# A change to a kernel

A Trainium2 kernel in raw Bass for eight cores. Each change is traced through the code before it is run; then its result is given, and at the end why.

## The inputs

From the reference program:

~~~python
D_MODEL = 2048
BATCH = 4
SEQ = 4096
DEPTH = 1
PLE_DIM = 256
D_FF = 4 * D_MODEL
EPS = 1e-6
GLA_HEADS = 4
GLA_KEY_W = D_MODEL // 4
GLA_VAL_W = D_MODEL // 2
GLA_DK = GLA_KEY_W // GLA_HEADS
GLA_DV = GLA_VAL_W // GLA_HEADS
GATE_RANK = 16
GATE_TAU = 16.0
CHUNK = 64
SB_W = D_MODEL // 2
SB_DH = 128
SB_HEADS = SB_W // SB_DH
SB_BLOCK = 128
IN_SPLITS = (GLA_KEY_W, GLA_KEY_W, GLA_VAL_W, GATE_RANK, GLA_VAL_W,
             SB_W, SB_W, SB_W, D_MODEL, D_MODEL)
IN_W = sum(IN_SPLITS)
kernel_name = "hybrid_gla_stickbreaking_gated_block"
def setup_inputs(seed: int = 0) -> dict:
    key = jax.random.key(seed)
    ks = jax.random.split(key, 20)
    def w(k, shape, fan_in):
        return jax.random.normal(k, shape, jnp.float32) * (fan_in ** -0.5)
    def gain(k, n):
        return 1.0 + 0.02 * jax.random.normal(k, (DEPTH, n), jnp.float32)
    return {
        "x": jax.random.normal(ks[0], (BATCH, SEQ, D_MODEL), jnp.float32),
        "p": jax.random.normal(ks[1], (DEPTH, BATCH, SEQ, PLE_DIM), jnp.float32),
        "norm_mix_pre": gain(ks[2], D_MODEL),
        "norm_mix_post": gain(ks[3], D_MODEL),
        "w_in": w(ks[4], (DEPTH, D_MODEL, IN_W), D_MODEL),
        "w_gate_up": w(ks[5], (DEPTH, GATE_RANK, GLA_KEY_W), GATE_RANK),
        "b_gate": 0.1 * jax.random.normal(ks[6], (DEPTH, GLA_KEY_W), jnp.float32),
        "gla_norm": gain(ks[7], GLA_DV),
        "w_branch_gla": w(ks[8], (DEPTH, GLA_VAL_W, D_MODEL), GLA_VAL_W),
        "w_branch_sb": w(ks[9], (DEPTH, SB_W, D_MODEL), SB_W),
        "w_out": w(ks[10], (DEPTH, D_MODEL, D_MODEL), D_MODEL),
        "norm_mlp_pre": gain(ks[11], D_MODEL),
        "norm_mlp_post": gain(ks[12], D_MODEL),
        "w_mlp_up": w(ks[13], (DEPTH, D_MODEL, D_FF), D_MODEL),
        "w_mlp_down": w(ks[14], (DEPTH, D_FF, D_MODEL), D_FF),
        "norm_ple": gain(ks[15], D_MODEL),
        "w_ple_gate": w(ks[16], (DEPTH, D_MODEL, D_MODEL), D_MODEL),
        "w_ple_proj": w(ks[17], (DEPTH, PLE_DIM, D_MODEL), PLE_DIM),
    }
~~~

## The kernel

This version passes the check below. Parts that the changes do not touch are left out, as marked.

~~~python
import numpy as np
import concourse.bass as bass
import concourse.mybir as mybir
from concourse.bass_utils import run_bass_kernel_spmd
from contextlib import ExitStack
from dataclasses import dataclass
F32 = mybir.dt.float32
BF16 = mybir.dt.bfloat16
AF = mybir.ActivationFunctionType
ALU = mybir.AluOpType
EPS = 1e-6
NSLOT = 5
SCALE = float(128 ** -0.5)
G_PRE, G_POST, G_MPRE, G_MPOST, G_PLE, G_GLA = 0, 16, 32, 48, 64, 80
NA = 24
class Marks:
    def __init__(self, nc, es, table):
        self.nc = nc
        self.es = es
        self.table = table
        self.made = {}
        self.handles = {}
        self.count = {}
    def handle(self, sem):
        if sem not in self.handles:
            self.handles[sem] = self.es.enter_context(self.nc.semaphore(sem))
        return self.handles[sem]
    def tick(self, sem, *events, by=1):
        self.count[sem] = self.count.get(sem, 0) + by
        for ev in events:
            self.made[ev] = (sem, self.count[sem])
        return self.handle(sem), by
    def at(self, *event):
        if self.table is None:
            return None, 0
        return self.table[event]
class Engine:
    def __init__(self, e, marks):
        self.e = e
        self.marks = marks
        self.seen = {}
    def wait_ge(self, sem, val):
        if sem is None or self.seen.get(sem, 0) >= val:
            return
        self.seen[sem] = val
        self.e.wait_ge(self.marks.handle(sem), val)
@dataclass
class Chunk:
    kind: str
    J: int
    t: int
    c: int
    bank: tuple = None
    pans: tuple = ()
    ends: tuple = ()
    q: int = 0
    atoms: int = 4
    alt: int = 0
@dataclass
class Item:
    op: str
    u: float = 0.0
    J: int = 0
    t: int = 0
    c: int = 0
    a: int = 0
    x: object = None
    bank: tuple = None
    rest: bool = False
class Banks:
    def __init__(self):
        self.uses = [0] * 8
        self.turn = [0] * 8
        self.n = 0
        self.held = set()
    def take(self, pool):
        b = min((b for b in pool if b not in self.held), key=lambda b: self.turn[b])
        self.uses[b] += 1
        self.touch(b)
        return b, self.uses[b]
    def touch(self, b):
        self.n += 1
        self.turn[b] = self.n
def spread(base, pieces, lo=0.0, hi=1.0):
    total = sum(i.u for i in base if not i.rest)
    n = len(pieces)
    due = [(lo + (hi - lo) * (k + 0.5) / n) * total for k in range(n)]
    left = list(pieces)
    near, till = [], 99
    for it in reversed(base):
        till = 0 if it.rest else till + 1
        near.append(till)
    near.reverse()
    out, done, k = [], 0.0, 0
    opened = set()
    held = False
    for it, till in zip(base, near):
        ending = 0 < till <= 8
        if ending:
            mine = []
            for q, p in zip([None] + left, left):
                if p.op in ("uu", "av", "otr") and p.x["g"] in opened or p.op == "kvload" and q in mine:
                    mine.append(p)
            if mine and (till % 3 == 2 or till == 1):
                for p in mine if till == 1 else mine[:1]:
                    out.append(p)
                    left.remove(p)
                    k += 1
        held = it.rest or held and not (it.op == "mm" and it.x.kind != "pp")
        while left and due[k] <= done and not held and not ending:
            p = left.pop(0)
            if p.op == "qk":
                opened.add(p.x["g"])
            out.append(p)
            k += 1
        out.append(it)
        if not it.rest:
            done += it.u
    out.extend(left)
    return out
def with_middles(base):
    out, late = [], []
    for it in base:
        out.append(it)
        if it.op == "mm":
            late = [(n - 1, m) for n, m in late]
            while late and late[0][0] <= 0:
                out.append(late.pop(0)[1])
        if (it.op == "mm" and it.a == it.x.atoms - 1 or it.op == "evac") and it.x.kind in ("go", "ga", "gb", "pg"):
            if it.x.kind == "go":
                late.append((2, Item("mid", 0, it.J, it.t, it.x.c, x=it.x)))
                late.append((4, Item("end", 0, it.J, it.t, it.x.c, x=it.x)))
                late.sort(key=lambda p: p[0])
            else:
                late.append((0 if it.op == "evac" else 2, Item("mid", 0, it.J, it.t, it.x.c, x=it.x)))
                late.sort(key=lambda p: p[0])
                if it.op == "evac":
                    out.append(late.pop(0)[1])
    return out + [m for n, m in late]
class Plan:
    def __init__(self):
        self.panels = []
        self.steps = []
        self.loads = []
        self.items = []
    def dense(self, kind, J, t, c, pans=(), q=0, atoms=4, u=16.0):
        x = Chunk(kind, J, t, c, pans=tuple(pans), q=q, atoms=atoms)
        return [Item("mm", u / atoms, J, t, c, a, x) for a in range(atoms)]
    def prep(self, J, t):
        return [Item("xprep", 0, J, t, f) for f in range(8)] + [Item("rstd_x", 6.0, J, t)]
    def two(self, kind, name, g, J, t, **kw):
        p = (name, g)
        return self.dense(kind, J, t, 2 * (g % 8 if name in ("up", "dn") else g), pans=(p,), **kw) + self.dense(kind, J, t, 2 * (g % 8 if name in ("up", "dn") else g) + 1, pans=(p,), **kw)
    def tm_half(self, kind, name, half, J, t):
        out = []
        for blk in range(4):
            out.extend(self.dense(kind, J, t, 4 * half + blk, pans=((name, 2 * half), (name, 2 * half + 1))))
        return out
    def proj_head(self, J, t):
        own = t == 1
        L = []
        L += self.dense("glr", J, t, 0)
        L += self.tm_half("gv", "gv", 0, J, t)
        for blk in range(4):
            L += self.dense("logit", J, t, blk, atoms=1, u=4.0)
        L += self.tm_half("gv", "gv", 1, J, t)
        if own:
            for g in range(4):
                L += self.two("go", "go", g, J, t)
        for g in range(2):
            for hh in range(2):
                L += self.dense("bt", J, t, 2 * g + hh, atoms=1, u=4.0)
            L += self.two("gk", "gk", g, J, t)
            if own:
                L += self.two("gq", "gq", g, J, t)
        for blk in range(4):
            L += self.dense("ktr", J, t, blk, atoms=1, u=1.0)
        return L
    def proj_tail(self, J, t):
        L = []
        for g in range(4):
            L += self.two("sk", "sk", g, J, t)
        for half in range(2):
            L += self.tm_half("sv", "sv", half, J, t)
        if t == 1:
            for g in range(4):
                L += self.two("sq", "sq", g, J, t)
        return L
    def gla(self, J):
        L = []
        for m in range(8):
            if m % 2 == 1:
                ob = {}
                L.append(Item("gla_sc", 1.0, J, 1, m))
                for b2 in range(2):
                    L.append(Item("gla_o", 2.0, J, 1, m, b2, x=ob))
                L.append(Item("gla_ss", 2.0, J, 1, m, x=ob))
            for b2 in range(2):
                L.append(Item("gla_kv", 1.0, J, m % 2, m, b2))
        return L
    def att(self, J):
        steps = []
        for h in range(8):
            blocks = [(Jk, m8) for Jk in range(J, -1, -1) for m8 in range(7, -1, -1)]
            for n, (Jk, m8) in enumerate(blocks):
                if m8 == 7:
                    self.loads.append((J, h, Jk))
                s = dict(g=len(self.steps), J=J, h=h, n=n, t=m8 % 2, bi=m8 // 2, load=len(self.loads) - 1, first=n == 0, last=n == len(blocks) - 1,
                         qlo=128 * (m8 // 2) if Jk == J else 0, masked=Jk == J and m8 % 2 == 1, m8=m8)
                self.steps.append(s)
                steps.append(s)
        l0 = steps[0]["load"]
        l1 = steps[-1]["load"]
        L = []
        n = len(steps)
        for i in range(n + 2):
            if i < n:
                L.append(Item("qk", 1.0, J, x=steps[i]))
            if 1 <= i <= n:
                L.append(Item("uu", 1.0, J, x=steps[i - 1]))
            if i >= 3 and steps[i - 3]["last"]:
                L.append(Item("otr", 1.0, J, x=steps[i - 3]))
            if i >= 2:
                s = steps[i - 2]
                L.append(Item("av", 1.0, J, x=s))
                if s["m8"] == 0 and s["load"] + 2 <= l1:
                    L.append(Item("kvload", 0, J, c=s["load"] + 2))
        L.append(Item("otr", 1.0, J, x=steps[-1]))
        first = [Item("kvload", 0, J, c=l0)]
        if l1 > l0:
            first.append(Item("kvload", 0, J, c=l0 + 1))
        return first, L
    def norm(self, J, which, att):
        L = [Item("rstd", 4.0, J, which, 0, rest=True)]
        name = "up" if which == 0 else "pg"
        order = (3, 4, 2, 1) if att else (2, 1, 3, 4, 5)
        held = [Chunk(name, J, 1, n, pans=((name, n // 2),)) for n in range(len(order))]
        group = dict(order=order, held=held, sb=5 if att else 6)
        for c in range(16):
            L.append(Item("nchunk", len(held), J, which, c, x=group, rest=True))
            if c % 2 == 0 and c:
                L.append(Item("npair", 4.0, J, which, c // 2 - 1, x=group, rest=True))
        L.append(Item("npair", 4.0, J, which, 7, x=group, rest=True))
        L.append(Item("nrstd", 0, J, which, x=group, rest=True))
        return L, [Item("evac", 0, J, 1, x.c, x=x) for x in held]
    def dense_stage(self, J, att):
        L = []
        for fp in range(8):
            L += self.two("ga", "ga", fp, J, 1)
            L += self.two("gb", "gb", fp, J, 1)
            L += self.two("brg", "br", fp, J, 1, atoms=2, u=8.0)
            L += self.two("brs", "br", fp, J, 1, atoms=2, u=8.0)
        L.append(Item("xqload", 0, J))
        for fp in range(8):
            L += self.two("out", "out", fp, J, 1)
        N, evacs = self.norm(J, 0, att)
        L += N + evacs
        h = len(evacs)
        for q in range(4):
            for fp in range(8):
                L += [i for i in self.two("up", "up", 8 * q + fp, J, 1, q=q) if q or i.c >= h]
                if q == 3 and fp == 3:
                    L.append(Item("hload", 0, J))
            for fp in range(8):
                if q == 3 and 1 <= fp <= 3:
                    L.append(Item("hload", 0, J, a=fp))
                L += self.two("dn", "dn", 8 * q + fp, J, 1, q=q)
        L.append(Item("hload2", 0, J))
        N, evacs = self.norm(J, 1, att)
        L += N
        h = len(evacs)
        tail = []
        tail += evacs[:4]
        done = 0
        for c in range(h, 16):
            chunk = [it for it in self.two("pg", "pg", c // 2, J, 1) if it.c == c]
            if c == h:
                tail += chunk[:3]
            while done < (2 if c == h else 0):
                tail += self.dense("pp", J, 1, done, atoms=1, u=2.0)
                done += 1
            tail += evacs[4:] + chunk[3:] if c == h else chunk
            while done <= c - (3 if c == h else 2):
                tail += self.dense("pp", J, 1, done, atoms=1, u=2.0)
                done += 1
        for c in range(done, 16):
            tail += self.dense("pp", J, 1, c, atoms=1, u=2.0)
        return L, tail
    def order(self):
        A = [Item("setup")]
        A += self.prep(0, 0)[:8]
        for J in range(4):
            D = []
            if J >= 2:
                D, tail = self.dense_stage(J - 2, True)
                D += spread(tail, self.prep(J, 0), 0.0, 1.0)
            N = self.proj_head(J, 0) + self.proj_tail(J, 0)
            if J == 0:
                N = N[:4] + self.prep(0, 0)[8:] + N[4:]
            D += spread(N, self.prep(J, 1), 0.1, 0.95)
            if J >= 1:
                D = spread(D, pieces, 0.015 if J >= 2 else 0.0, 0.98)
            A += D
            A += self.proj_head(J, 1)
            T = spread(self.proj_tail(J, 1), self.gla(J), 0.0, 0.95)
            if J == 0:
                T = spread(T, self.prep(1, 0), 0.0, 0.95)
            first, pieces = self.att(J)
            A += T + first
            A.append(Item("decs", 0, J))
        D, tail = self.dense_stage(2, True)
        A += spread(D + tail, pieces, 0.015, 0.98)
        D, tail = self.dense_stage(3, False)
        A += D + tail
        self.items = with_middles(A)
    def place(self):
        B = Banks()
        nx = nev = 0
        where = {}
        last_of = {}
        for n, it in enumerate(self.items):
            x = it.x
            if it.op == "mm" and it.a == 0:
                x.bank = B.take((0, 1, 2))
                x.ends = []
            if it.op == "nchunk" and it.c == 0:
                for b, ch in zip(x["order"], x["held"]):
                    B.uses[b] += 1
                    B.held.add(b)
                    ch.bank = (b, B.uses[b])
                    ch.ends = []
                B.uses[x["sb"]] += 1
                B.held.add(x["sb"])
                x["bank"] = (x["sb"], B.uses[x["sb"]])
            if it.op == "nrstd":
                B.held.discard(x["sb"])
                B.touch(x["sb"])
            if it.op == "evac":
                B.held.discard(x.bank[0])
                if x.bank[0] < 3:
                    B.touch(x.bank[0])
            if it.op == "rstd":
                it.bank = B.take((0, 1, 2))
            if it.op == "rstd_x":
                it.bank = B.take((0, 1, 2))
                it.x = B.take((0, 1, 2))
            if it.op == "gla_sc":
                it.bank = B.take((3,))
            if it.op == "gla_ss":
                it.bank = B.take((3,))
            if it.op == "gla_o":
                it.bank = B.take((6 + it.a,))
                x[it.a] = it.bank
            if it.op == "gla_kv":
                it.bank = B.take((4 + it.a,))
            if it.op == "qk":
                x["z"] = B.take((3, 4, 5))
            if it.op == "av":
                x["out"] = {half: B.take((6 + half,)) for half in range(x["qlo"] // 256, 2)}
            if it.op == "otr":
                it.bank = B.take((3, 4, 5))
            if it.op == "xprep" or it.op == "hload" and it.a == 0:
                it.bank = nx
                nx += 2 if it.op == "hload" else 1
            chunks = []
            if it.op == "mm" and it.a == 0:
                chunks = [x]
            if it.op == "nchunk" and it.c == 0:
                chunks = x["held"]
            for ch in chunks:
                group = []
                for p in ch.pans:
                    key = (ch.J, ch.t, p)
                    if key not in where:
                        where[key] = len(self.panels)
                        self.panels.append(p)
                    group.append(where[key])
                    last_of[where[key]] = ch
                ch.pans = tuple(group)
                if ch.kind in ("gv", "sk", "sv", "sq"):
                    ch.alt = nev % 2
                    nev += 1
                if ch.kind == "dn" and ch.q == 0:
                    ch.alt = nev % 2
                    nev += 1
        for p, ch in last_of.items():
            ch.ends.append(p)
        return self
def build_once(table):
    nc = bass.Bass("TRN2", target_bir_lowering=False)
    def dram(name, shape, dt=F32, kind="ExternalInput"):
        return nc.dram_tensor(name, shape, dt, kind=kind).ap()
    xs = dram("xs", [8, 128, 8192])
    pp = dram("pp", [4, 128, 1024])
    wd = {}
    for nm, n in (("gq", 2), ("gk", 2), ("go", 4), ("sq", 4), ("sk", 4), ("ga", 8), ("gb", 8), ("br", 8), ("out", 8), ("up", 32), ("dn", 32), ("pg", 8), ("gv", 4), ("sv", 4)):
        wd[nm] = dram("w_" + nm, [n, 128, 4096])
    w_pp = dram("w_pp", [128, 4096])
    w_glr = dram("w_glr", [128, 256])
    wg1 = dram("wg1", [32, 512])
    gains_d = dram("gains", [128, 96])
    consts_d = dram("consts", [128, 640])
    y = dram("y", [4, 128, 8192], F32, "ExternalOutput")
    kcache = dram("kcache", [4, 8, 128, 2, 512], BF16, "Internal")
    vcache = dram("vcache", [4, 8, 128, 2, 4, 130], BF16, "Internal")
    h1d = dram("h1d", [128, 8192], F32, "Internal")
    rbd = dram("rbd", [4, 128, 512], F32, "Internal")
    plan = Plan()
    plan.order()
    plan.place()
    items = plan.items
    with ExitStack() as es:
        e = es.enter_context
        M = Marks(nc, es, table)
        tick, at = M.tick, M.at
        pe, act, dve, pool, sp = (Engine(x, M) for x in (nc.tensor, nc.scalar, nc.vector, nc.gpsimd, nc.sync))
        def sb(name, shape, dt):
            return e(nc.sbuf_tensor(name, shape, dt))
        ring = [sb("ring%d" % i, [128, 4096], BF16) for i in range(NSLOT)]
        xst = [sb("xst%d" % i, [128, 1024], F32) for i in range(2)]
        rb = [sb("rb%d" % i, [128, 512], F32) for i in range(3)]
        acc = [sb("acc%d" % i, [128, 512], F32) for i in range(2)]
        sqt = sb("sqt", [128, 1024], F32)
        Tst = sb("Tst", [128, 4, 256], F32)
        S_bf = sb("S_bf", [128, 4, 256], BF16)
        decs = sb("decs", [128, 9, 4], F32)
        gains = sb("gains_sb", [128, 96], F32)
        triN = sb("triN", [128, 128], F32)
        maskC = sb("maskC", [128, 128], BF16)
        onesf = sb("onesf", [128, 128], F32)
        idb = sb("idb", [128, 128], BF16)
        onesb = sb("onesb", [128, 128], BF16)
        whole = sb("whole", [128, 129], F32)
        negUb = sb("negUb", [128, 128], BF16)
        negM = sb("negM", [128, 128], BF16)
        wglr = sb("wglr", [128, 256], BF16)
        wg1sb = sb("wg1sb", [32, 512], F32)
        pT = sb("pT", [128, 1024], BF16)
        rT = sb("rT", [128, 2, 4], F32)
        areas = {"S0": 32, "S1": 32, "B": 32, "C": 16.125, "W": 17.25}
        raw = {k: sb("area" + k, [128, int(kb * 512)], BF16) for k, kb in areas.items()}
        def carve(area, off_kb, shape, dt):
            nel = int(np.prod(shape[1:]))
            nbytes = nel * (4 if dt == F32 else 2)
            lo = int(off_kb * 1024)
            assert lo + nbytes <= areas[area] * 1024
            v = raw[area][0:shape[0], lo // 2: (lo + nbytes) // 2]
            if dt == F32:
                v = v.bitcast(F32)
            if len(shape) == 3:
                v = v.rearrange("p (a b) -> p a b", a=shape[1])
            elif len(shape) == 4:
                v = v.rearrange("p (a b c) -> p a b c", a=shape[1], b=shape[2])
            return v
        S2 = ("S0", "S1")
        uO = [carve(s, 0, [128, 16, 512], BF16) for s in S2]
        oaT = [carve(s, 16, [128, 8, 512], BF16) for s in S2]
        qob = [carve(s, 24, [128, 8, 512], BF16) for s in S2]
        fT = [[carve(s, 2 * c, [128, 512], F32) for c in range(16)] for s in S2]
        fP = [[carve(s, 4 * c, [128, 1024], F32) for c in range(8)] for s in S2]
        st_ = [[carve(s, 24 + 2 * i, [128, 512], F32) for i in range(4)] for s in S2]
        x0 = [carve("S1", 4 * i, [128, 1024], F32) for i in range(8)]
        xq = [[carve(s, 8 * i, [128, 2048], F32) for i in range(4)] for s in S2]
        uN = [carve("B", 0, [128, 16, 512], BF16), carve("S1", 16, [128, 16, 512], BF16)]
        gv = [carve("B", 16, [128, 4, 1024], BF16), carve("B", 0, [128, 4, 1024], BF16)]
        ktok = [carve("B", 24, [128, 4, 512], BF16), carve("B", 28, [128, 4, 512], BF16)]
# ... lines 467 to 478 left out
        sp_tok = carve("C", 0, [128, 4, 512], F32)
        glrT1 = sb("glrT1", [32, 512], F32)
        eb = [carve("C", 8 + 2 * i, [128, 512], F32) for i in range(2)]
        enb = [carve("C", 12 + 2 * i, [128, 512], F32) for i in range(2)]
# ... lines 483 to 496 left out
        ps = [e(nc.psum_tensor("ps%d" % i, [128, 512], F32)) for i in range(8)]
        def U(J, t):
            return uO[J % 2] if t else uN[J == 1]
        def rx(t):
            return rb[0] if t else rb[2]
        def rg(J):
            return rb[2] if J == 3 else rb[1]
        def xin(n):
            return x0[n] if n < 8 else xst[n % 2]
        def hx(c, n):
            if c < 8:
                return hq[c // 4][:, (c % 4) * 512:(c % 4 + 1) * 512]
            if c < 12:
                k = c - 8
                return xst[(n + k // 2) % 2][:, (k % 2) * 512:(k % 2 + 1) * 512]
            return hq[2][:, (c - 12) * 512:(c - 11) * 512]
        hn = {it.J: it.bank for it in items if it.op == "hload" and it.a == 0}
        def tensor_program():
            mm = nc.tensor.matmul
            def chunk_atom(x, a):
# ... lines 517 to 542 left out
                elif kind in ("brg", "brs"):
                    O = oaT[J % 2] if kind == "brg" else qob[J % 2]
# ... lines 545 to 572 left out
                elif kind == "ktr":
                    pe.wait_ge(*at("idb"))
                    for h in range(4):
                        pe.wait_ge(*at("ki", J, t, h))
                        last = nc.tensor.transpose(out=bk[:].bitcast(BF16)[:, h * 128:(h + 1) * 128], in_=kiT[t][:, h, x.c * 128:(x.c + 1) * 128], identity=idb[:])
                elif kind == "pp":
                    pe.wait_ge(*at("wpp", J))
                    pe.wait_ge(*at("pT", J))
                    for kk in range(2):
                        last = mm(bk[:], wpp[:, kk * 2048 + x.c * 128:kk * 2048 + (x.c + 1) * 128], pT[:, kk * 512:(kk + 1) * 512], start=kk == 0, stop=kk == 1)
                if a == x.atoms - 1:
                    done = [("full", b, k)] + [("panel_done", p) for p in x.ends]
                    if kind == "dn" and x.c == 15:
                        done.append(("dn_read", J, x.q))
                    last.then_inc(*tick("psum_full", *done))
            for it in items:
                J, t, c, x = it.J, it.t, it.c, it.x
# ... lines 590 to 610 left out
                elif it.op == "nchunk":
                    kind = "up" if t == 0 else "pg"
                    if c == 0:
                        for ch in x["held"]:
                            b, k = ch.bank
                            if k > 1:
                                pe.wait_ge(*at("free", b, k - 1))
                            pe.wait_ge(*at("panel", ch.pans[0]))
                    pe.wait_ge(*at("u2", J, kind, c))
                    for ch in x["held"]:
                        b, k = ch.bank
                        o = c * 256 + (ch.c % 2) * 128
# ... lines 623 to 682 left out
                elif it.op == "qk":
# ... lines 684 to 689 left out
                    Q = qob[J % 2]
                    m = mm(ps[b][:, qlo:512], Kt[x["load"] % 2][:, x["t"], x["bi"] * 128:(x["bi"] + 1) * 128], Q[:, h, qlo:512], start=True, stop=not x["masked"])
                    if x["masked"]:
                        pe.wait_ge(*at("negM"))
# ... lines 694 to 701 left out
                elif it.op == "av":
# ... lines 703 to 705 left out
                    for half, (b, k) in x["out"].items():
                        if k > 1:
                            pe.wait_ge(*at("free", b, k - 1))
                        for blk in range(max(2 * half, x["qlo"] // 128), 2 * half + 2):
                            m = mm(ps[b][:, (blk % 2) * 256:(blk % 2) * 256 + 129], Ab[g % 2][:, blk * 128:(blk + 1) * 128], Vt[x["load"] % 2][:, x["t"], x["bi"], 0:129], start=True, stop=True)
                        done = [("full", b, k)]
                        if half:
                            done.append(("A_used", g))
                            if x["m8"] == 0:
                                done.append(("KV_used", x["load"]))
                        m.then_inc(*tick("att_values", *done))
                elif it.op == "otr":
                    b, k = it.bank
# ... lines 719 to 724 left out
        def scalar_program():
            fn = nc.scalar.activation
            sqn = 0
            def square_acc(ac, first, src, *key, also=()):
                nonlocal sqn
                if first:
                    fn(out=ac[:], in_=src, func=AF.Square).then_inc(*tick("act_first_square", ("sq0",) + key))
                    return
                n = sqn
                sqn += 1
                if n >= 2:
                    act.wait_ge(*at("sqt_added", n - 2))
                fn(out=sqt[:, (n % 2) * 512:(n % 2 + 1) * 512], in_=src, func=AF.Square).then_inc(*tick("act_square", ("sqt", n), *also))
            def rstd(b, k, r, *key):
                act.wait_ge(*at("full", b, k))
                fn(out=r[:], in_=ps[b][:], func=AF.Ln, scale=1.0 / 2048, bias=EPS).then_inc(*tick("act_rstd_ln", ("free", b, k), ("rln",) + key))
                act.wait_ge(*at("rln", *key))
                fn(out=r[:], in_=r[:], func=AF.Exp, scale=-0.5).then_inc(*tick("act_rstd", ("r",) + key))
            def sigmoid_end(t, *key):
                act.wait_ge(*at("den", *key))
                fn(out=t[:], in_=t[:], func=AF.Ln).then_inc(*tick("act_sig_ln", ("sln",) + key))
                act.wait_ge(*at("sln", *key))
                fn(out=t[:], in_=t[:], func=AF.Exp, scale=-1.0).then_inc(*tick("act_sigmoid", ("sig",) + key))
            def chunk_out(x):
# ... lines 749 to 760 left out
                elif kind == "logit":
                    act.wait_ge(*at("full", b, k))
                    if J or t:
                        for h in range(8):
                            pj, pt_ = (J, 0) if t else (J - 1, 1)
# ... lines 766 to 773 left out
                elif kind == "bt":
# ... lines 775 to 780 left out
                    if J and c == 0:
                        act.wait_ge(*at("decs", J - 1))
                    if (J or t) and c == 0:
                        pj, pt_ = (J, 0) if t else (J - 1, 1)
                        for half in range(2):
# ... lines 786 to 826 left out
            for it in items:
                J, t, c, x = it.J, it.t, it.c, it.x
                if it.op == "mm" and it.a == x.atoms - 1 or it.op == "evac":
                    chunk_out(x)
                elif it.op == "mid":
# ... lines 832 to 838 left out
                elif it.op == "rstd":
                    b, k = it.bank
                    act.wait_ge(*at("rb_stored", min(J + 1, 3)))
                    rstd(b, k, rb[0], "m", J, t)
                elif it.op == "rstd_x":
# ... lines 844 to 858 left out
                elif it.op == "nchunk":
                    kind = "up" if t == 0 else "pg"
                    T = mT if t == 0 else fT[J % 2]
# ... lines 862 to 913 left out
        def vector_program():
            V = nc.vector
            sqn = 0
            accn = {0: None, 1: None}
            def square_add(ai, first, *key):
                nonlocal sqn
                if first:
                    accn[ai] = ("sq0",) + key
                    return None
                n = sqn
                sqn += 1
                dve.wait_ge(*at("sqt", n))
                dve.wait_ge(*at(*accn[ai]))
                ev = ("sqt_added", n)
                accn[ai] = ev
                return V.tensor_tensor(out=acc[ai][:], in0=acc[ai][:], in1=sqt[:, (n % 2) * 512:(n % 2 + 1) * 512], op=ALU.add), ev
            def sigmoid_mid(t, *key):
                dve.wait_ge(*at("ex", *key))
                V.tensor_scalar(out=t[:], in0=t[:], scalar1=1e18, scalar2=1.0, op0=ALU.min, op1=ALU.add).then_inc(*tick("dve_sig_den", ("den",) + key))
            def chunk_out(x):
                b, k = x.bank
# ... lines 935 to 941 left out
                if kind == "glr":
# ... lines 943 to 945 left out
                    V.tensor_tensor(out=glrT1[0:16, :], in0=bk[0:16, :], in1=rx(t)[0:16, :], op=ALU.mult).then_inc(*tick("dve_glr", ("free", b, k), ("glr", J, t)))
                elif kind == "gv" and not x.alt:
                    dve.wait_ge(*at("full", b, k))
                    dve.wait_ge(*at("rT", J, t))
# ... lines 950 to 967 left out
                elif kind == "gk":
                    dve.wait_ge(*at("full", b, k))
                    if not t and J >= 2 and c == 0:
                        for cc in range(12, 16):
                            dve.wait_ge(*at("y_added", J - 2, cc))
# ... lines 973 to 981 left out
                elif kind == "sk":
                    dve.wait_ge(*at("full", b, k))
                    V.tensor_tensor(out=kst[:, c, :], in0=bk[:], in1=rx(t)[:], op=ALU.mult).then_inc(*tick("dve_k", ("free", b, k), ("ks", J, t, c)))
                elif kind == "sv" and not x.alt:
                    dve.wait_ge(*at("full", b, k))
                    V.tensor_scalar(out=vst[:, (c // 4) * 4:(c // 4) * 4 + 4, c % 4, 0:128], in0=bk[:].rearrange("p (h d) -> p h d", h=4), scalar1=rT[:, t, c % 4:c % 4 + 1], scalar2=None, op0=ALU.mult).then_inc(*tick("dve_v", ("free", b, k), ("vs", J, t, c)))
# ... lines 988 to 1019 left out
                elif kind == "dn":
                    F = fT[J % 2][c]
                    done = [("free", b, k), ("f", J, x.q, c)]
                    if x.q == 0:
                        if not x.alt:
                            dve.wait_ge(*at("full", b, k))
                            V.tensor_copy(out=F[:], in_=bk[:]).then_inc(*tick("dve_f", *done))
                    else:
                        dve.wait_ge(*at("full", b, k))
                        dve.wait_ge(*at("f", J, x.q - 1, c))
                        V.tensor_tensor(out=F[:], in0=F[:], in1=bk[:], op=ALU.add).then_inc(*tick("dve_f", *done))
                    if x.q == 3:
                        got = square_add(0, c == 0, J, 1)
                        if got:
                            got[0].then_inc(*tick("dve_square_added", got[1], *([("sumsq", J, 1)] if c == 15 else [])))
                elif kind == "pg":
# ... lines 1036 to 1040 left out
                    V.tensor_tensor(out=tt[:], in0=bk[:], in1=rb[1][:], op=ALU.mult).then_inc(*tick("dve_gate_in", ("gate_in", J, c), ("free", b, k)))
                elif kind == "pp":
                    tt = pt[c % 4]
                    dve.wait_ge(*at("full", b, k))
                    dve.wait_ge(*at("sig", "pg", J, c))
                    V.tensor_tensor(out=tt[:], in0=bk[:], in1=tt[:], op=ALU.mult).then_inc(*tick("dve_embedded", ("embedded", J, c), ("free", b, k)))
            for it in items:
                J, t, c, x = it.J, it.t, it.c, it.x
                if it.op == "setup":
# ... lines 1050 to 1055 left out
                    V.memset(decs[:], 1.0).then_inc(*tick("dve_setup", ("onesf",)))
                elif it.op == "mm" and it.a == x.atoms - 1 or it.op == "evac":
                    chunk_out(x)
                elif it.op == "mid":
# ... lines 1060 to 1080 left out
                elif it.op == "nchunk":
                    T = mT[c] if t == 0 else fT[J % 2][c]
                    gi = G_POST if t == 0 else G_MPOST
                    if t == 0:
                        dve.wait_ge(*at("xq", J, c // 4))
                        add = xq[J % 2][c // 4][:, (c % 4) * 512:(c % 4 + 1) * 512]
                    else:
                        dve.wait_ge(*at("hx", J, c))
                        add = hx(c, hn[J])
                    dve.wait_ge(*at("r", "m", J, t))
                    V.scalar_tensor_tensor(out=T[:], in0=T[:], scalar=gains[:, gi + c:gi + c + 1], in1=rb[0][:], op0=ALU.mult, op1=ALU.mult).then_inc(*tick("dve_normed", ("hn", J, t, c)))
                    dve.wait_ge(*at("hn", J, t, c))
                    done = [("h", J, t, c)]
                    if t and c in (9, 11):
                        done.append(("xst_free", hn[J] + (c - 9) // 2))
                    V.tensor_tensor(out=T[:], in0=T[:], in1=add, op=ALU.add).then_inc(*tick("dve_residual", *done))
                elif it.op == "npair":
                    dve.wait_ge(*at("psq", J, t, c))
                    if c:
                        dve.wait_ge(*at("pair_used", J, t, c - 1))
                    V.tensor_tensor(out=acc[0][:], in0=sqt[:, 0:512], in1=sqt[:, 512:1024], op=ALU.add).then_inc(*tick("dve_pair", ("pair", J, t, c)))
                elif it.op == "gla_sc":
                    b, k = it.bank
                    if c > 1:
                        dve.wait_ge(*at("gss", J, c - 2))
                    for h in range(4):
                        if J or c:
                            dve.wait_ge(*at("T", J if c else J - 1, (c - 1) % 8, h))
                        if c > 0:
# ... lines 1110 to 1133 left out
                elif it.op == "gla_kv":
                    b, k = it.bank
                    dve.wait_ge(*at("full", b, k))
                    for i in range(2):
                        h = it.a * 2 + i
                        if J or c:
                            dve.wait_ge(*at("T", J if c else J - 1, (c - 1) % 8, h))
                        else:
# ... lines 1142 to 1144 left out
                        elif J:
                            dve.wait_ge(*at("decs", J - 1))
                        m = V.scalar_tensor_tensor(out=Tst[:, h, :], in0=Tst[:, h, :], scalar=decs[:, c, h:h + 1], in1=ps[b][:, i * 256:(i + 1) * 256], op0=ALU.mult, op1=ALU.add)
                        m.then_inc(*tick("dve_state", ("T", J, c, h), *([("free", b, k)] if i else [])))
                elif it.op == "decs":
# ... lines 1150 to 1152 left out
                elif it.op == "av":
                    g = x["g"]
                    for half, (b, k) in x["out"].items():
                        dve.wait_ge(*at("full", b, k))
                        for blk in range(max(2 * half, x["qlo"] // 128), 2 * half + 2):
                            o = ps[b][:, (blk % 2) * 256:(blk % 2) * 256 + 129]
                            a = aco[:, blk, :]
                            done = [("acc", g, blk)]
                            if blk % 2:
                                done.append(("free", b, k))
                            if x["masked"] and blk == x["bi"]:
                                if x["h"] == 0 and blk == 3:
                                    dve.wait_ge(*at("gla_end", J))
                                if g >= 8:
                                    dve.wait_ge(*at("acc", g - 1 - 7 + x["m8"], blk))
                                m = V.tensor_tensor(out=a, in0=o, in1=whole[:], op=ALU.add)
                            else:
                                dve.wait_ge(*at("acc", g - 1, blk))
                                if x["last"]:
                                    if x["h"]:
                                        dve.wait_ge(*at("obt_read", J, x["h"] - 1))
                                    m = V.scalar_tensor_tensor(out=obt[:, blk, :], in0=o[:, 0:128], scalar=a[:, 128:129], in1=a[:, 0:128], op0=ALU.mult, op1=ALU.add)
                                else:
                                    m = V.scalar_tensor_tensor(out=a, in0=o, scalar=a[:, 128:129], in1=a, op0=ALU.mult, op1=ALU.add)
                            m.then_inc(*tick("dve_attended", *done))
        def gpsimd_program():
            G = nc.gpsimd
            issued = 0
            def panel_load():
                nonlocal issued
                p = issued
                issued += 1
                if p >= NSLOT:
                    pool.wait_ge(*at("panel_done", p - NSLOT))
                name, i = plan.panels[p]
                G.dma_start(out=ring[p % NSLOT][:], in_=wd[name][i]).then_inc(*tick("ring%d_loaded" % (p % NSLOT), ("panel", p), by=16))
            for it in items:
                J, t, c, x = it.J, it.t, it.c, it.x
                if it.op == "setup":
                    G.dma_start(out=wglr[:], in_=w_glr).then_inc(*tick("wglr_loaded", ("wglr",), by=16))
                    pool.wait_ge(*at("xst", 4))
                    while issued < NSLOT:
                        panel_load()
                    for buf, lo, ev in ((idb, 0, "idb"), (negM, 128, "negM"), (negUb, 256, "negU"), (maskC, 512, "maskC")):
                        G.dma_start(out=buf[:], in_=consts_d[:, lo:lo + 128]).then_inc(*tick(ev + "_loaded", (ev,), by=16))
                elif it.op == "mm" and it.a == x.atoms - 1 or it.op == "evac":
                    if x.kind == "brs":
                        fp, i = x.c // 2, x.c % 2
# ... lines 1201 to 1203 left out
                        if x.c == 0:
                            for h in range(8):
                                pool.wait_ge(*at("k_stored", last_proj(J)[0], last_proj(J)[1], h))
                            for half in range(2):
                                pool.wait_ge(*at("v_stored", last_proj(J)[0], last_proj(J)[1], half))
                        G.tensor_tensor(out=yT[:, x.c, :], in0=sg[s][:], in1=sg[s + 2][:], op=ALU.add).then_inc(*tick("pool_y", ("y", J, x.c)))
                    if x.kind == "pp":
                        pool.wait_ge(*at("embedded", J, x.c))
                        pool.wait_ge(*at("h", J, 1, x.c))
                        G.tensor_tensor(out=fT[J % 2][x.c][:], in0=fT[J % 2][x.c][:], in1=pt[x.c % 4][:], op=ALU.add).then_inc(*tick("pool_y_added", ("y_added", J, x.c)))
                    for _ in x.ends:
                        if issued < len(plan.panels):
                            panel_load()
                elif it.op == "hload2":
                    if J:
                        pool.wait_ge(*at("embedded", J - 1, 15))
                    G.dma_start(out=pT[:], in_=pp[J]).then_inc(*tick("pT_loaded", ("pT", J), by=16))
                elif it.op == "nchunk" and t == 1 and c == 3:
                    pool.wait_ge(*at("h", J, 1, 3))
                    G.dma_start(out=wpp[:], in_=w_pp).then_inc(*tick("wpp_loaded", ("wpp", J), by=16))
        def last_proj(J):
            return (min(J + 1, 3), 1)
        xsrc = {}
        xtile = {it.bank: (it.J, it.t, 2 * it.c + 1) for it in items if it.op == "xprep"}
        for it in items:
# ... lines 1229 to 1233 left out
        def sync_program():
            S = nc.sync
            issued = 0
            def xst_load():
# ... lines 1238 to 1244 left out
                elif n >= 10:
                    sp.wait_ge(*at("xst_free", n - 2))
                done = [("xst", n)]
                if h1:
                    for i in range(2):
                        sp.wait_ge(*at("h1_stored", h1[0], h1[1] + i))
                        done.append(("hx", h1[0], h1[1] + i))
                S.dma_start(out=xin(n)[:], in_=src).then_inc(*tick("x0_%d_loaded" % n if n < 8 else "xst%d_loaded" % (n % 2), *done, by=16))
            def gate_rms_load(J):
                sp.wait_ge(*at("rb_stored", J))
                if 0 < J < 3:
                    sp.wait_ge(*at("gate_in", J - 1, 15))
                if J == 3:
                    for cc in range(8):
                        sp.wait_ge(*at("ks", 3, 0, cc))
                S.dma_start(out=rg(J)[:], in_=rbd[J]).then_inc(*tick("gate_rms_loaded", ("gate_rms", J), by=16))
            for it in items:
# ... lines 1262 to 1267 left out
                elif it.op == "rstd_x" and t == 1:
                    sp.wait_ge(*at("r", "x", J, 1))
                    S.dma_start(out=rbd[J], in_=rb[0][:]).then_inc(*tick("rb_stored", ("rb_stored", J), by=16))
                    if J:
                        gate_rms_load(J - 1)
                elif it.op == "xprep" and (J or t or c >= 6):
                    if issued < len(xsrc) and xsrc[issued][1] is None:
                        xst_load()
                elif it.op == "mm" and it.a == x.atoms - 1 or it.op == "evac":
                    k = x.kind
                    if k == "sk":
                        sp.wait_ge(*at("ks", J, t, x.c))
                        S.dma_start(out=kcache[J, x.c, :, t, :], in_=kst[:, x.c, :]).then_inc(*tick("kst%d_stored" % x.c, ("k_stored", J, t, x.c), by=16))
                    if k == "sv" and x.c % 4 == 3:
# ... lines 1282 to 1285 left out
                        S.dma_start(out=vcache[J, 4 * half:4 * half + 4, :, t, :, :].rearrange("h p b d -> p h (b d)"),
                                    in_=vst[:, 4 * half:4 * half + 4, :, :].rearrange("p h b d -> p h (b d)")).then_inc(*tick("vst%d_stored" % half, ("v_stored", J, t, half), by=16))
                    if k == "pp":
                        sp.wait_ge(*at("y_added", J, x.c))
                        S.dma_start(out=y[J, :, x.c * 512:(x.c + 1) * 512], in_=fT[J % 2][x.c][:]).then_inc(*tick("y%d_stored" % x.c, ("y_stored", J, x.c), by=16))
# ... lines 1291 to 1339 left out
def build():
    made = build_once(None)[1]
    return build_once(made)[0]
def _fm(W):
    K, N = W.shape
    return np.ascontiguousarray(W.reshape(K // 128, 128, N // 256, 256).transpose(2, 1, 0, 3).reshape(N // 256, 128, (K // 128) * 256))
def _tm(W):
    K, N = W.shape
    return np.ascontiguousarray(W.reshape(2, 8, 128, N // 512, 512).transpose(3, 0, 2, 1, 4).reshape(2 * (N // 512), 128, 4096))
def prep_shared(inp):
# ... lines 1350 to 1368 left out
    gains = np.zeros((128, 96), np.float32)
    for i, k in enumerate(("norm_mix_pre", "norm_mix_post", "norm_mlp_pre", "norm_mlp_post", "norm_ple")):
        gains[:, 16 * i:16 * i + 16] = f(inp[k])[0].reshape(16, 128).T
    gains[:, 80:82] = f(inp["gla_norm"])[0].reshape(2, 128).T
# ... lines 1373 to 1382 left out
def _tokens(xb, c):
    blocks = xb.reshape(32, 128, -1)
    if c == 0:
        blocks = np.concatenate([np.zeros_like(blocks[:1]), blocks[:31]], 0)
    return blocks.reshape(4, 4, 2, 128, -1)
def _featmajor(t):
    return t.T.reshape(-1, 128, 512).transpose(1, 0, 2).reshape(128, -1)
def prep_core(inp, b, c):
    x = np.asarray(inp["x"], dtype=np.float32)
    p = np.asarray(inp["p"], dtype=np.float32)
    xb = _tokens(x[b], c)
    pb = _tokens(p[0, b], c)
    xs = np.stack([_featmajor(xb[j, :, t].reshape(512, 2048)) for j in range(4) for t in range(2)], 0)
    pp = np.stack([_featmajor(pb[j, :, 1].reshape(512, 256)) for j in range(4)], 0)
    return {"xs": np.ascontiguousarray(xs), "pp": np.ascontiguousarray(pp)}
_CACHE = {}
def kernel(**inputs):
    if "nc" not in _CACHE:
        _CACHE["nc"] = build()
    nc = _CACHE["nc"]
    shared = prep_shared(inputs)
    in_maps = []
    for core in range(8):
        b, c = core // 2, core % 2
        m = dict(shared)
        m.update(prep_core(inputs, b, c))
        in_maps.append(m)
# ... lines 1410 to 1418 left out
~~~

## The check

Each version is built for the chip and then run in the instruction-level simulator with its race detector on. The run must end, and the outputs must be finite and agree with the reference within bounds. A version can fail by a data race, a semaphore race, a deadlock, NaN or inf, wrong values, a read of memory that it has not written, or a refusal by the build. The simulator fills memory that was never written with NaN and refuses most reads of bytes that still belong to an earlier tile.

## Change 1, to the kernel above

~~~diff
--- before.py
+++ after.py
@@ -94,7 +94,7 @@
     out, done, k = [], 0.0, 0
     opened = set()
     held = False
-    for it, till in zip(base, near):
+    for at, (it, till) in enumerate(zip(base, near)):
         ending = 0 < till <= 8
         if ending:
             mine = []
@@ -106,8 +106,9 @@
                     out.append(p)
                     left.remove(p)
                     k += 1
-        held = it.rest or held and not (it.op == "mm" and it.x.kind != "pp")
-        while left and due[k] <= done and not held and not ending:
+        held = it.rest or held and (any(i.op == "evac" for i in base[at:at + 10]) or not (it.op == "mm" and it.x.kind != "pp"))
+        late = sum(1 for d in due[k:k + 8] if d <= done)
+        for _ in range(0 if held or ending else min(late, 2 if late > 6 else 1)):
             p = left.pop(0)
             if p.op == "qk":
                 opened.add(p.x["g"])
@@ -233,9 +234,9 @@
     def norm(self, J, which, att):
         L = [Item("rstd", 4.0, J, which, 0, rest=True)]
         name = "up" if which == 0 else "pg"
-        order = (3, 4, 2, 1) if att else (2, 1, 3, 4, 5)
+        order = (3, 4, 2, 1, 6, 7)
         held = [Chunk(name, J, 1, n, pans=((name, n // 2),)) for n in range(len(order))]
-        group = dict(order=order, held=held, sb=5 if att else 6)
+        group = dict(order=order, held=held, sb=5)
         for c in range(16):
             L.append(Item("nchunk", len(held), J, which, c, x=group, rest=True))
             if c % 2 == 0 and c:
@@ -276,7 +277,7 @@
             chunk = [it for it in self.two("pg", "pg", c // 2, J, 1) if it.c == c]
             if c == h:
                 tail += chunk[:3]
-            while done < (2 if c == h else 0):
+            while c == h and done < 2:
                 tail += self.dense("pp", J, 1, done, atoms=1, u=2.0)
                 done += 1
             tail += evacs[4:] + chunk[3:] if c == h else chunk
~~~

### Trace

1. The diff, hunk by hunk.
 - `spread`, loop head: adds the index `at`; no buffer is touched.
 - `spread`, body: `held` now also stays true while an `evac` lies in `base[at:at + 10]`, and at most one piece (two when `late > 6`) is placed per base item, where the old `while` placed every due piece.
 - `norm`: `order` becomes `(3, 4, 2, 1, 6, 7)` for both values of `att`, so six chunks are held instead of four or five; `sb` is always bank 5.
 - `dense_stage` tail: the `while` condition is rewritten. Through `h = len(evacs)`, h becomes 6, which shifts the tail and the `up` filter.

2. The name `at`. `spread` is a module-level function, and the `at` of `tick, at = M.tick, M.at` is local to `build_once`. The new loop variable shadows nothing that `spread` calls.

3. Piece rate. Is the limit of one or two per item too slow? For J = 1 the base has glr 4, gv 32, logit 4, bt 4, gk 16, ktr 4, sk 32 and sv 32 atoms, 128 in all, plus 9 prep items. The pieces of `att(0)` are 64 steps times three, 8 `otr` and a few loads, about 200. That is about 1.5 per item. When seven of the next eight dues are late, two go out, so the lag stays near seven. When two are popped, `late > 6` guarantees that `left` holds at least seven. Any remainder leaves through `out.extend(left)`, still in order and before `A += self.proj_head(J, 1)`. For J = 1 no piece is lost or reordered against another.

4. Banks 6 and 7 against attention. `av` takes `(6 + half,)`, and `take` runs `min` over the banks not in `held`; an `av` inside the held span would make that `min` empty. The `ending` branch flushes opened `uu`, `av` and `otr` pieces by `till == 1`, and the rest items keep `held` true. In norm 0 the six evacs follow directly; evac is no `mm`, so `held` persists until the first `up` atom that has no evac in its window. In norm 1 the tail starts evac 0–3, three atoms of pg 6, pp 0, pp 1, evac 4, evac 5. Inner `spread` calls add one `xprep` there: the tail total is 10·16 + 16·2 = 192, due[0] = 0.5/9·192 = 10.7, and done reaches 12 after three atoms. At the first pg atom, evac 4 sits six positions on, within ten. `held` therefore covers both evacs, and no `qk` or `av` falls in between.

5. Bank 5 as `sb`. `nrstd` discards it before the evacs, and `qk` is kept out until `held` falls. Banks 1 and 2 are released by evacs 3 and 2 before pg 6 takes from `(0, 1, 2)`. `rstd` takes its bank before the hold, and bank 0 is never in `order`. The entry wait `pe.wait_ge(*at("free", b, k - 1))` covers the earlier `av` use of banks 6 and 7. This closes.

6. Panels. Six held chunks use three panels, `n // 2` = 0, 0, 1, 1, 2, 2. Before the norm, all panels up to P−1 have ended, and `panel_load` runs five ahead, so P to P+4 have been issued against NSLOT = 5. Chunks 1, 3 and 5 end them. The `up` filter `i.c >= h` drops c 0–5 and keeps 6 and 7 of panel 3. Panel supply holds.

7. The tail with h = 6 and the `pt` buffers. The printed `pp` branch has `tt = pt[c % 4]`, waits `("sig", "pg", J, c)` and multiplies in place. The gate of pg chunk c therefore lives in `pt[c % 4]` until pp c has consumed it: first DVE, then the pool add that reads `pt[x.c % 4]`. There are four buffers. Which pp has been placed before each pg write?
 - Old, h = 4: evac 0–3 fill pt 0–3; pp 0, pp 1; pg 4 finishes into pt[0]; pg 5 into pt[1]; then `done <= 3` gives pp 2 and pp 3; pg 6 into pt[2]. Every write follows its pp.
 - Old, h = 5: evac 0–3; pp 0, pp 1; evac 4 into pt[0]; pg 5 into pt[1]; `done <= 5 - 3` gives pp 2; pg 6 into pt[2]; then pp 3 and pp 4; pg 7 into pt[3]. Again exact.
 - New, h = 6, c = 6: evac 0–3 fill pt 0–3; three atoms of pg 6; `while c == h and done < 2` gives pp 0 and pp 1; `evacs[4:]` is now evac 4 into pt[0] and evac 5 into pt[1]; `chunk[3:]` finishes pg 6, which belongs in pt[2]. Only after that does `while done <= c - 3` place pp 2 and pp 3.
 So pg 6 is handled when pp 2 has not yet been placed, and pt[2] still holds the gate of chunk 2.

8. Could another item bring pp 2 forward? `spread` keeps base order, and `with_middles` only inserts `mid` and `end` items. DVE runs `chunk_out(x)` at the atom with `it.a == x.atoms - 1`, the single atom of `chunk[3:]`, so its write for pg 6 precedes its work for pp 2 on one in-order queue. This happens first in `dense_stage(0, True)` and again in every later stage, whatever the timing.

9. What does the pg write do then? The lines before `out=tt[:], in0=bk[:], in1=rb[1][:]` in the `pg` branch are left out, the buffer guard among them. If the guard waits for the earlier user of the buffer, chunk c − 4, the event is `("y_added", J, 2)` or its like. That is ticked by the pool at pp 2 after `pool.wait_ge(*at("embedded", J, x.c))`, and `embedded` for chunk 2 is ticked by DVE in the pp 2 branch, later than the blocked instruction. DVE waits for the pool, the pool for DVE, and neither can move. If no guard stood there, the gate of chunk 2 would be overwritten before pp 2 multiplies by it, giving wrong values. The passing order keeps exactly one pp ahead of each reuse, and pool reads `pt` on another engine, so a guard is needed to keep the old version free of a race with the pool add.

10. Remaining place: the rewritten `while c == h and done < 2` equals the old condition, so it does not supply the third pp that six held chunks need.

11. Weighing. Bank holding, panel supply and piece placement close on printed lines. The tail does not: with h = 6 three gates reuse pt 0–2 after only two pp chunks. On every schedule this makes DVE wait for work that stands behind it in its own queue. The forecast is a deadlock at the first `pg` stage, with wrong values as the lesser alternative should the unseen guard be missing.

Verdict before the run: it deadlocks (chance of passing: 5 in 100).

### Result

The version deadlocked.

~~~text
DeadlockException: Deadlock detected!
simulate(): machine quiescent with 5 timeline(s) still parked — deadlock:
  Core 0: PL waits for DVE, DVE waits for PL.
  Core 0: PL is stuck at I-49584 (EventSemaphore, just before kernel.py:1214): dve_embedded (Sem167) is 2 and must be >= 3. DVE I-40870 (TensorTensor, kernel.py:1047) would add 1, but comes 4 instructions after I-40866, where DVE is stuck; 61 more instructions would add to it.
  Core 0: DVE is stuck at I-40866 (EventSemaphore, just before kernel.py:1042): pool_y_added (Sem233) is 2 and must be >= 3. PL I-49585 (TensorTensor, kernel.py:1214) would add 1, but comes 1 instruction after I-49584, where PL is stuck; 61 more instructions would add to it.
  Core 0: PE is stuck at I-8757 (EventSemaphore, just before kernel.py:583): dve_gate_in (Sem164) is 6 and must be >= 7. DVE I-40867 (TensorTensor, kernel.py:1042) would add 1, but comes 1 instruction after I-40866, where DVE is stuck; 57 more instructions would add to it.
  Core 0: SP is stuck at I-51044 (EventSemaphore, just before kernel.py:1291): pool_y_added (Sem233) is 2 and must be >= 3. PL I-49585 (TensorTensor, kernel.py:1214) would add 1, but comes 1 instruction after I-49584, where PL is stuck; 61 more instructions would add to it.
  Core 0: ACT is stuck at I-31248 (EventSemaphore, just before kernel.py:827): dve_gate_in (Sem164) is 6 and must be >= 7. DVE I-40867 (TensorTensor, kernel.py:1042) would add 1, but comes 1 instruction after I-40866, where DVE is stuck; 57 more instructions would add to it.
~~~

## Trying a fix

Steps 7 to 9 found this fault. DVE's dve_gate_in for pg 6 needs pool_y_added (Sem233) at 3; PL needs dve_embedded (Sem167) at 3, from pp 2. Merely raising the pp bound would deadlock instead: pg 6, pp 0, pp 1, pp 2 rotate over banks 0 to 2, so this patch puts pp 0 before pg 6.

~~~diff
--- before.py
+++ after.py
@@ -277,6 +277,8 @@
             chunk = [it for it in self.two("pg", "pg", c // 2, J, 1) if it.c == c]
             if c == h:
+                tail += self.dense("pp", J, 1, done, atoms=1, u=2.0)
+                done += 1
                 tail += chunk[:3]
-            while c == h and done < 2:
+            while c == h and done < 3:
                 tail += self.dense("pp", J, 1, done, atoms=1, u=2.0)
                 done += 1
~~~

The order becomes pp 0, three atoms of pg 6, pp 1, pp 2, evac 4, evac 5, the last atom, pp 3. Their banks are 0 for pp 0, 2 for pg 6, 1 for pp 1 and 0 for pp 2, which waits only for pp 0. Later gates keep their pp ahead. Even with an xprep between, evac 4 stays within the ten-item window. Later stages with banks 6 and 7 held never ran, so a hidden fault remains possible. Chance of passing: 80 in 100.

The patched version passed the check.

The run confirms that the patch cures the cycle; it was not run on a chip. It keeps six held chunks and banks 6 and 7, but gives up issuing pg 6's first three atoms ahead of pp 0. All of pg 6 could instead follow pp 2 and `evacs[4:]`, and there too pp 0 comes before pg 6. The bank rotation rests on recounting; no run tested the raised bound alone.

## Why change 1 failed

A wait on an in-order engine cannot be met by work that stands behind it on that engine, even by way of another engine. The rule comes from the code and the message. Before the change, with h = 4 or 5, the tail placed pp 2 ahead of pg 6. A chip would hang too: the Trainium skill names unsatisfiable semaphore waits as a cause of hangs.

The trace in hindsight. The forecast was right, and by the right cause. Steps 7 to 9 decided it. The counts in steps 3 (128 atoms, 9 prep items), 4 (192, 10.7, 12) and 7 recompute correctly.

One claim is false. Step 9 says "exactly one pp ahead of each reuse"; the surplus beyond the pp needed is 0 or 1. With h = 5, pg 5 has pp 1 as its last, a surplus of 0, while with h = 4, pg 4 has pp 1 beyond pp 0, a surplus of 1.

Step 9 inferred the left-out guard, and the message confirms it as `y_added`, so the alternative of wrong values is settled. Step 6 rests partly on left-out lines, such as the `panel_done` tick of the held chunks, so step 11 says too much when it lets panel supply close on printed lines. The patched version passed with six held chunks, so bank holding and panel supply held in that run.

Step 10 finds one pp missing. The trace does not say that a higher bound alone would give pp 2 the bank of the open pg 6; a repair has to count the banks too.

To carry over. When a change raises the number of chunks held before a tail that reuses a small buffer ring, list for every reuse which consumer must already stand earlier in the same engine's order, and check that the tail places it. When a consumer is moved forward, recount the banks of the chunks still open.
